# A change to a kernel

A Trainium2 kernel in Tile. Each change is traced through the code before it is run; then its result is given, and at the end why.

## The inputs

From the reference program:

~~~python
D_MODEL = 1024
BATCH = 1
SEQ = 1024
DEPTH = 1
DEC_BATCH = 8
DEC_SEQ = 8
PAST_LEN = 2048
PAGE_SIZE = 128
N_META = 16
D_FF = 2816
DN_DK = 128
DN_DV = 128
DN_HEADS = D_MODEL // DN_DV
DN_CONV = 4
DN_CHUNK = 64
SWA_HD = 128
SWA_HEADS = D_MODEL // SWA_HD
SWA_KV_HEADS = SWA_HEADS // 4
SWA_GROUP = SWA_HEADS // SWA_KV_HEADS
WINDOW = 128
SWA_BLOCK = 128
RMS_EPS = 1e-6
L2_EPS = 1e-6
DN_QK_W = DN_HEADS * DN_DK
DN_V_W = DN_HEADS * DN_DV
DN_CONV_W = 2 * DN_QK_W + DN_V_W
SWA_Q_W = SWA_HEADS * SWA_HD
SWA_KV_W = SWA_KV_HEADS * SWA_HD
IN_SIZES = (DN_CONV_W, DN_V_W, DN_HEADS, DN_HEADS, SWA_Q_W, SWA_KV_W, SWA_KV_W, D_MODEL, D_MODEL)
D_IN = sum(IN_SIZES)
kernel_name = 'hybrid_gdn_swa_macaron_step'
~~~

The reference program's inputs, by name, type and shape:

~~~text
x_prompt: float32 [1, 1024, 1024]
x_sample: float32 [8, 8, 1024]
state_dn_conv: float32 [1, 8, 3, 3072]
state_dn_ssm: float32 [1, 8, 8, 128, 128]
cache_swa_meta_k: float32 [1, 8, 16, 2, 128]
cache_swa_meta_v: float32 [1, 8, 16, 2, 128]
cache_swa_k: float32 [1, 8, 128, 2, 128]
cache_swa_v: float32 [1, 8, 128, 2, 128]
meta_tokens: float32 [16, 1024]
ffn1_norm_pre: float32 [1, 1024]
ffn1_norm_post: float32 [1, 1024]
ffn1_w_gate: float32 [1, 1024, 2816]
ffn1_w_up: float32 [1, 1024, 2816]
ffn1_w_down: float32 [1, 2816, 1024]
mix_norm_pre: float32 [1, 1024]
mix_norm_post: float32 [1, 1024]
w_in: float32 [1, 1024, 7696]
dn_conv_w: float32 [1, 4, 3072]
dn_a_log: float32 [1, 8]
dn_dt_bias: float32 [1, 8]
dn_norm_w: float32 [1, 128]
swa_sinks: float32 [1, 8]
w_out: float32 [1, 1024, 1024]
ffn2_norm_pre: float32 [1, 1024]
ffn2_norm_post: float32 [1, 1024]
ffn2_w_gate: float32 [1, 1024, 2816]
ffn2_w_up: float32 [1, 1024, 2816]
ffn2_w_down: float32 [1, 2816, 1024]
~~~

## The kernel

This version passes the check below. Parts that the changes do not touch are left out, as marked.

~~~python
import itertools
from contextlib import ExitStack
import numpy as np
import concourse.bass as bass
import concourse.tile as tile
from concourse import mybir
F32 = mybir.dt.float32
F32R = mybir.dt.float32r
BF16 = mybir.dt.bfloat16
AF = mybir.ActivationFunctionType
ALU = mybir.AluOpType
AX = mybir.AxisListType
# ... lines 13 to 16 left out
KD = D // P
# ... lines 18 to 22 left out
CHUNKS = [(0, 512), (512, 256), (768, 336)]
CW = 512
CHUNK_TILES = [(0, 1, 2, 3), (4, 5), (6, 7, 8)]
WHOLE = tuple((i, 0, n) for i, (_, n) in enumerate(CHUNKS))
PIECES = ((0, 0, 256), (0, 256, 256)) + WHOLE[1:]
WHERE = [(i, TILES[t][0] - CHUNKS[i][0]) for i in range(3) for t in CHUNK_TILES[i]]
def f32(ap):
    return ap.bitcast(F32)
class Ctx:
# ... lines 32 to 34 left out
    def name(self, s):
        self.n += 1
        return f"{s}_{self.n}"
    def pool(self, es, name, bufs=1, space=None, side="left"):
# ... lines 39 to 45 left out
        return es.enter_context(self.tc.tile_pool(name=name, **kw))
# ... lines 47 to 49 left out
def late_load(c, dst, src):
    c.tc.keep_in_program_order(c.nc.sync.dma_start(dst, src))
def bcast_rows(ap, n=P):
    return bass.AP(tensor=ap.tensor, offset=ap.offset, ap=[[0, n]] + [list(x) for x in ap.ap])
def rstd(c, pool, x, n, scale, eps, tag, dump=None, pin=lambda op: op):
# ... lines 55 to 58 left out
    c.squares.append(pin(nc.scalar.activation(dump[:n], x[:n], AF.Square, accum_out=r[:n])).ins)
    nc.gpsimd.tensor_scalar(out=r[:n], in0=r[:n], scalar1=scale, scalar2=eps, op0=ALU.mult, op1=ALU.add)
    c.factors.append(nc.gpsimd.tensor_tensor(out=r[:n], in0=r[:n], in1=c.mhalf[:n, 0:1], op=ALU.pow).ins)
    return r
def normed(c, pool, x, n, g, dump=None, pin=lambda op: op):
    r = rstd(c, pool, x, n, 1.0 / D, EPS, "n", dump, pin)
    pin(c.nc.vector.scalar_tensor_tensor(out=x[:n], in0=x[:n], scalar=r[:n, 0:1], in1=g[:n], op0=ALU.mult,
                                         op1=ALU.mult))
def pre_norm(c, pool, psum, x, out, n, g, evac):
# ... lines 68 to 76 left out
    evac(ps[:, :, :n])
    yield
def to_chunk(c, xT, t):
    col = WHERE[t][1]
    def evac(ps):
        n = ps.shape[2]
        for k in range(0, KD, 4):
            hi, lo = (x[:, k:k + 4, col:col + n] for x in xT)
            c.nc.scalar.copy(hi, ps[:, k:k + 4])
            c.nc.vector.tensor_tensor(out=lo, in0=ps[:, k:k + 4], in1=f32(hi), op=ALU.subtract)
    return evac
def mm3_steps(nc, ps, w, x, k_range, first=True, last=True):
    n = len(k_range)
    for i, (wh, wl, xh, xl) in enumerate((*w(k), *x(k)) for k in k_range):
        nc.tensor.matmul(ps, wh, xh, start=first and i == 0, stop=False)
        yield
        nc.tensor.matmul(ps, wh, xl, start=False, stop=False)
        yield
        nc.tensor.matmul(ps, wl, xh, start=False, stop=last and i == n - 1)
        yield
def mm3(*args):
    drain(mm3_steps(*args))
def drain(steps):
    for _ in steps:
        pass
def weave(*streams):
    order = sorted((a + (b - a) * (i + 0.5) / n, j) for j, (g, a, b, n) in enumerate(streams) for i in range(n))
    for _, j in order:
        next(streams[j][0], None)
    for g, *_ in streams:
        drain(g)
def chained(*gens):
    for g in gens:
        yield from g
def steps_of(g, n):
    return itertools.islice(g, n)
# ... lines 113 to 115 left out
class Ffn:
    def __init__(self, c, names, I, ntok, h_d, plain):
# ... lines 118 to 120 left out
        self.order = (plain[0], *(f for f in range(NF // 2) if f not in plain), plain[1])
        self.half = ntok // 2
        self.tail = self.half - 512
        self.parts = ((0, 256), (256, self.half))
        self.rows = [P] * 8 + [2 * self.tail]
        self.X = {p: [None, None] for p in range(1, 8)}
        self.st, self.ready, self.early, self.fin, self.late = {}, {}, {}, {}, iter(())
    def x_tiles(self, pool, p, parts):
        for i in parts:
            lo, hi = self.parts[i]
            self.X[p][i] = tuple(self.c.t(pool, [P, 4, hi - lo], F32R, tag=f"x{p}{i}{x}") for x in "hl")
    def place(self, psum, p, i, o, src, n):
# ... lines 133 to 136 left out
        hi, lo = (x[:, :, o:o + n] for x in self.X[p][i])
        nc.scalar.copy(hi, ps[:, :, :n])
        nc.vector.tensor_tensor(out=lo, in0=ps[:, :, :n], in1=f32(hi), op=ALU.subtract)
    def where(self, t):
        return (1, 256, self.tail) if t == 8 else (t % 4 // 2, t % 2 * P, P)
    def left(self, psum, x, t):
# ... lines 143 to 146 left out
    def right(self, pool, psum, x, y, t):
# ... lines 148 to 150 left out
        s = self.c.t(pool, [P, 512], tag="sum", bufs=2)[:n]
        op = lambda e, out, a, b, o: e.tensor_tensor(out=out, in0=a, in1=b, op=o)
        op(nc.vector, s, y1, y2, ALU.add)
        op(nc.vector, y1, x1, y1, ALU.subtract)
        op(nc.gpsimd, x1, s, x1, ALU.subtract)
        op(nc.gpsimd, x2, x2, x1, ALU.subtract)
# ... lines 157 to 159 left out
    def raw(self, kind, fs, names, pin=lambda op: op):
        b = [{} for _ in fs]
        for name in names:
            r, s = int(name[0]) - 1, int(name[1]) - 1
            if kind == "d":
                r, s = s, r
            for x, f in zip(b, fs):
                x[name] = self.c.t(self.rawp, [P, 512], tag="raw")
                pin(self.nc.sync.dma_start(x[name].rearrange("p (k t) -> p k t", t=P),
                                           self.src[kind][f + s * (NF // 2)][:, 4 * r:4 * r + 4]))
        return b
    def difference(self, b, name, x, y, pin=lambda op: op):
        if name not in b:
            b[name] = self.c.t(self.tp, [P, 512], tag="T")
            pin(self.nc.vector.tensor_tensor(out=b[name], in0=b[x], in1=b[y], op=ALU.subtract))
        return b[name]
    def w_op(self, b, p, key=None):
        if key in self.ready:
            return self.ready.pop(key)
        c, nc, made = self.c, self.nc, lambda *a: self.difference(b, *a)
        if p == 4:
            made("T1", "12", "11")
            s = made("T2", "22", "T1")
            nc.vector.tensor_tensor(out=s, in0=b["21"], in1=s, op=ALU.subtract)
        elif p == 7:
            s = made("T3", "22", "12")
        elif p == 5:
            s = made("T1", "12", "11")
        elif p == 6:
            made("T1", "12", "11")
            s = made("T2", "22", "T1")
        else:
            s = b[{1: "11", 2: "21", 3: "22"}[p]]
        return self.w_split(self.wp, s)
    def w_split(self, pool, s):
        hi, lo = (self.c.t(pool, [P, 512], F32R, tag=f"w{x}") for x in "hl")
        self.nc.scalar.copy(hi, s)
        self.nc.gpsimd.tensor_tensor(out=lo, in0=s, in1=f32(hi), op=ALU.subtract)
        return hi, lo
    def ahead(self, pool, tag):
        for kind in "gu":
            r = f32(self.c.t(pool, [P, KD, P], F32R, tag=tag))
            self.nc.sync.dma_start(r, self.src[kind][self.order[0]])
            r = r.rearrange("p k t -> p (k t)")
            for p, name in ((1, "11"), (2, "21")):
                b = {name: r[:, 512 * (p - 1):512 * p]}
                self.ready[self.order[0], kind, p] = self.w_op(b, p)
    def sixth_ahead(self):
        b, = self.raw("g", self.order[:1], ("11", "12", "22"), self.c.tc.keep_in_program_order)
        t = self.c.t(self.rawp, [P, 512], tag="raw")
        for out, x, y in ((t, b["12"], b["11"]), (b["22"], b["22"], t)):
            self.nc.vector.tensor_tensor(out=out, in0=x, in1=y, op=ALU.subtract)
        self.ready[self.order[0], "g", 6] = self.w_split(self.wp, b["22"])
    def view(self, ps, parts):
        return ps[:, 256 + self.parts[parts[0]][0]:256 + self.parts[parts[-1]][1]]
    def cols(self, a, parts):
        return a[:, self.parts[parts[0]][0]:self.parts[parts[-1]][1]]
    def product(self, ps, w, p, parts, first):
        for k in range(4):
            for a, b in FAST:
                for i in parts:
                    self.nc.tensor.matmul(self.view(ps, (i,)), w[a][:, k * P:(k + 1) * P], self.X[p][i][b][:, k, :],
                                          start=first and k + a + b == 0, stop=k == 3 and a == 1, skip_group_check=not first)
                yield
    def v(self, tag):
        return self.c.t(self.vp[tag], [P, self.half], tag=tag)
    def gate_up(self, f, kind, prods, b, parts=(0, 1), a_bank="A"):
        nc = self.nc
        st = self.st.setdefault((f, kind), {})
        for p in prods:
            w = self.w_op(b, p, (f, kind, p)) if (p, "w") not in st else st[p, "w"]
            if len(parts) == 1:
                st[p, "w"] = w
            bank = {1: a_bank, 2: a_bank, 6: "B", 7: "B", 4: "B", 5: "C", 3: "C"}[p]
            first = p not in (2, 3)
            if bank == "B" or first and bank not in st:
                st[bank] = self.c.t(self.pb[bank], [P, 1024], tag=bank)
            yield from self.product(st[bank], w, p, parts, first)
            ps, sl = self.view(st[bank], parts), lambda a: self.cols(a, parts)
            if p == 1:
                if "s" not in st:
                    st["s"] = self.v("s" + kind)
                nc.scalar.copy(sl(st["s"]), ps)
            elif p == 2:
                if kind == "g":
# ... lines 245 to 249 left out
                    nc.vector.tensor_tensor(out=h, in0=h, in1=ps, op=ALU.mult)
            else:
                out, x = {6: ("u2", "s"), 7: ("s", "u2"), 4: ("s", "s"), 3: ("u2", "u2"), 5: (None, None)}[p]
                if out:
                    if out not in st:
                        st[out] = self.v(out + kind)
# ... lines 256 to 262 stand in the diff
        c, nc = self.c, self.nc
        g, u = self.st[f, "g"], self.st[f, "u"]
        op = lambda out, x, y, o: nc.vector.tensor_tensor(out=out, in0=x, in1=y, op=o)
        stores = []
        def times(key):
            (nc.vector if f == self.order[-1] and key != "u3" else nc.gpsimd).tensor_tensor(out=g[key], in0=g[key], in1=u[key], op=ALU.mult)
            return g[key]
        def split(p, s):
            hs = c.t(self.hsp, [P, 2, self.half], F32R, tag="hs")
            if f == self.order[-1] and p not in (1, 4):
# ... lines 273 to 275 left out
            op(hs[:, 1], s, f32(hs[:, 0]), ALU.subtract)
            stores.append((self.h_d[f, p - 1].rearrange("p (x t) -> p x t", x=2), f32(hs)))
        def store(queue=nc.sync if f == self.order[-1] else nc.scalar):
# ... lines 279 to 283 left out
        h22 = times("u3")
# ... lines 285 to 302 left out
        op(s2, s1, h11, ALU.subtract)
# ... lines 304 to 307 left out
        op(s1, h12, s2, ALU.subtract)
# ... lines 309 to 313 left out
        op(h21, h11, h21, ALU.subtract)
# ... lines 315 to 330 left out
    def start(self, i, split):
        f = self.order[i]
        b = self.early.pop(f, None) or {k: {} if (f, k, 1) in self.ready else self.raw(k, (f,), ("11", "21"))[0]
                                        for k in "gu"}
        for parts in ((0,), (1,)) if split else ((0, 1),):
            for p in (1, 2):
                for kind in "gu":
                    yield from self.gate_up(f, kind, (p,), b[kind], parts, "A" if kind == "g" else "C")
        for kind in "gu":
            for key in ("A", "C", (1, "w"), (2, "w")):
# ... lines 341 to 354 stand in the diff
                        next(self.late)
    def values(self, hbp, group, p):
        hb = [self.c.t(hbp, [P, 2, self.half], F32R, tag="hb") for _ in group]
        for x, f in zip(hb, group):
            self.nc.sync.dma_start(f32(x), self.h_d[f, p - 1].rearrange("p (x t) -> p x t", x=2))
        return hb
    def turns(self, ds, items, parts):
        ps = {}
        for d in ds:
            self.psy.append(self.psy.pop(0))
            ps[d] = self.c.t(self.psy[-1], [P, 1024], tag="y")
        for j, (w, hb) in enumerate(items):
            for d in ds:
                for x, y in FAST:
                    for i in parts:
                        lo, hi = self.parts[i]
                        self.nc.tensor.matmul(self.view(ps[d], (i,)), w[x][:, d * P:(d + 1) * P], hb[:, y, lo:hi],
                                              start=j + x + y == 0, stop=j == len(items) - 1 and x == 1)
        for d in ds:
            yield d, self.view(ps[d], parts)
    def down(self, groups, accp, hbp, last_hbp=lambda hbp: hbp):
# ... lines 376 to 379 left out
        part = lambda p, d, parts: self.cols(acc[p][:, d], parts)
        both = (0, 1)
        for vi, group in enumerate(groups[:-1]):
            got, ahead = {}, iter(())
            if vi == 0:
                runs = (1, 2, 3, 6, 5, 7, 4)
                b = self.raw("d", group, ("11", "21"))
                got[1] = self.values(hbp, group, 1)
                for x, y in zip(b, self.raw("d", group, ("22", "12"))):
                    x.update(y)
            else:
                runs = (1, 6, 5, 2, 7, 4, 3)
                b = self.raw("d", group, ("11", "12", "22", "21"))
            for p in runs:
                if p in (6, 4):
                    for x in b:
                        self.difference(x, "T1", "12", "11", c.tc.keep_in_program_order if vi == 0 else lambda op: op)
# ... lines 397 to 399 left out
                w = [self.w_op(x, p) for x in b]
                items = list(zip(w, got.pop(p, None) or self.values(hbp, group, p)))
# ... lines 402 to 409 left out
        b = self.raw("d", group, ("11", "21", "12", "22"))
        first = [self.values(hbp, group, p) for p in (1, 2)]
# ... lines 412 to 416 left out
        def beside(n):
# ... lines 418 to 420 left out
        def block(q, column, hb, ds, parts):
            items = [(x, y) for row, h in zip("12", hb) for x, y in zip(w[row + column], h)]
            for d, v in self.turns(ds, items, parts):
                dve(part(q, d, parts), part(q, d, parts), v)
                yield
        for n, (q, column, ds) in enumerate((q, column, ds) for q, column in ((2, "1"), (3, "2"))
                                            for ds in (((0,), (1,)), ((2,), (3,)) if q == 2 else ((2, 3),))):
            beside(n)
            for d in ds:
                yield from block(q, column, first, d, both)
        second = [self.values(hbp2, group, p) for p in (8, 4)]
        beside(4)
        for i in range(2):
            for q, column in ((4, "1"), (5, "2")):
                for ds in ((0, 1), (2,), (3,)) if i == 0 and q == 4 and hbp2 is hbp else ((0,), (1,), (2,), (3,)):
                    yield from block(q, column, second, ds, (i,))
# ... lines 437 to 447 left out
    def end(self, psum, pool, t, finish):
# ... lines 449 to 453 left out
        next(self.fin[t])
# ... lines 455 to 462 left out
    def tail_steps(self, psum, pool, finish, what):
        for t in what:
            if t is None:
                pass
            elif isinstance(t, tuple):
                next(self.fin[t[0]], None)
# ... lines 469 to 486 left out
def ba_weights(c, pool, I):
    raw = c.t(pool, [P, KD, 16], tag="baraw", bufs=1)
    late_load(c, raw, I["w_ba"])
    w = c.t(pool, [P, KD, 32], F32R, tag="ba", bufs=1)
    c.nc.scalar.copy(w[:, :, 0:16], raw)
    c.nc.gpsimd.tensor_tensor(out=w[:, :, 16:32], in0=raw, in1=f32(w[:, :, 0:16]), op=ALU.subtract)
# ... lines 493 to 506 left out
    live = (r < 80)
    same = (seq[:, None] == seq[None, :]) & live[:, None] & live[None, :]
# ... lines 509 to 535 left out
class Mixer:
    def __init__(self, c, xT, I, O, es, ba_w):
        self.c, self.nc, self.xT, self.I, self.O, self.ba_w = c, c.nc, xT, I, O, ba_w
# ... lines 539 to 544 left out
        self.ek = ExitStack()
# ... lines 546 to 577 left out
        c, nc, I = self.c, self.nc, self.I
# ... lines 579 to 583 left out
        nc.gpsimd.memset(self.ones, 1.0)
    def k(self, col, w=P, n=P):
        c_ident = self.c.ident
        return c_ident[:n, :w] if col == C_IDENT else self.cst[:n, col - P:col - P + w]
    def ps(self, shape, tag, bufs=1):
        return self.c.t(self.psgu if tag == "gu" else self.psum, shape, tag=tag, bufs=None if tag == "gu" else bufs)
    def w_load(self, col, queue):
# ... lines 591 to 603 stand in the diff
    def proj_steps(self, col, evac, ntok=NTOK, order=WHOLE):
        w = self.ready.pop(col, None) or self.w_in(col)
        for piece in order:
            yield from self.proj_piece(w, piece, evac, ntok)
    def proj_piece(self, w, piece, evac, ntok):
        i, o, n = piece
        c0 = CHUNKS[i][0] + o
        n = min(n, ntok - c0)
        ps = self.ps([P, 512], "gu")
        yield from mm3_steps(self.nc, ps[:, :n], lambda k: (w[0][:, k], w[1][:, k]),
                             lambda k: tuple(x[:, k, o:o + n] for x in self.xT[i]), range(KD))
        evac(i, c0, n, ps)
# ... lines 616 to 620 left out
            for k in range(KD):
                for x in range(2):
                    nc.tensor.matmul(ps[:32, :n], w[:, k], self.xT[i][x][:, k, o:o + n], start=k + x == 0,
                                     stop=k + x == KD)
                    yield
            nc.scalar.copy(self.ba[:32, c0:c0 + n], ps[:32, :n])
    def before(self, rest):
# ... lines 628 to 640 stand in the diff
        pt = self.ps([P, 9, 16], "tr", 3)
        fold = c.t(tp, [32, 16], tag="fold")
        nc.vector.tensor_tensor(out=fold, in0=self.k(C_IDENT, 32, 32)[:, 0:16], in1=self.k(C_IDENT, 32, 32)[:, 16:32],
                                op=ALU.add)
        for t, (t0, n) in enumerate(TILES):
            nc.tensor.matmul(pt[:n, t, :], ba[:32, t0:t0 + n], fold, start=True, stop=True)
        bt = c.t(tp, [P, 9, 16], tag="bt")
# ... lines 648 to 659 left out
        c.tc.keep_in_program_order(nc.scalar.activation(ea, ea, AF.Exp))
        x, e, z, z2, p = w("x"), w("e"), w("z"), w("z2"), w("p")
        bc = lambda a: a.unsqueeze(1).to_broadcast([P, 9, H])
# ... lines 663 to 678 left out
        nc.vector.tensor_tensor(out=g8x, in0=g[:80, 8, :].unsqueeze(1).to_broadcast([80, 8, H]),
                                in1=self.smask[:80, 0:8].unsqueeze(2).to_broadcast([80, 8, H]), op=ALU.mult)
# ... lines 681 to 715 left out
    def conv_steps(self, j, pool, tag, bufs, out, order=WHOLE):
# ... lines 717 to 721 left out
        def evac(i, c0, n, ps):
            if i < 2:
                nc.scalar.copy(pc[:, 3 + c0:3 + c0 + n], ps[:, :n])
            else:
                e = 1024 - c0
                nc.scalar.copy(pc[:, 3 + c0:3 + 1024], ps[:, 0:e])
                nc.scalar.copy(pc[:, 0:3], ps[:, e + 77:e + 80])
                nc.scalar.copy(sv[:, :, 3:11], ps[:, e:e + 64].rearrange("p (s w) -> p s w", w=8))
                nc.scalar.copy(pc[:, M0C + 3:M0C + 19], ps[:, e + 64:e + 80])
        yield from self.proj_steps(j, evac, order=order)
        pool = pool()
        st = c.t(pool, [P, 27], tag="cst", bufs=2)
        nc.gpsimd.tensor_copy(st[:, 0:24].rearrange("p (s w) -> p s w", w=3), sv[:, :, 8:11])
        nc.gpsimd.tensor_copy(st[:, 24:27], pc[:, 1024:1027])
        nc.sync.dma_start(self.O["conv"][:, j, :], st)
# ... lines 737 to 752 left out
    def keys_conv(self, h, order=WHOLE):
        return self.conv_steps(8 + h, lambda: self.kpool, "cv", 4, self.x[h], order)
# ... lines 755 to 757 left out
    def decays(self, h):
        nc, dt = self.nc, self.x[h]["dt"]
        pin = self.c.tc.keep_in_program_order if h else lambda op: op
        pin(nc.gpsimd.tensor_tensor(out=dt[:, 0:8, :], in0=dt[:, 0:8, :],
                                    in1=self.k(C_MNEG).unsqueeze(1).to_broadcast([P, 8, P]), op=ALU.add))
# ... lines 763 to 767 left out
    def keys(self, h):
# ... lines 769 to 799 left out
        nc.vector.tensor_tensor(out=kt, in0=kt, in1=sd.unsqueeze(2).to_broadcast([P, 9, P]), op=ALU.mult)
# ... lines 801 to 820 left out
        for t0 in (0, 4, 8):
            products(t0)
            if t0 == 8:
                for store in ((self.dt_d[h][:, 0:8, :], dt[:, 0:8, :]), (self.dt_d[h][0:80, 8, 0:80], dt[0:80, 8, 0:80])):
                    c.tc.keep_in_program_order(nc.sync.dma_start(*store))
# ... lines 826 to 830 left out
    def all_keys(self):
        c = self.c
        with ExitStack() as ek:
# ... lines 834 to 836 left out
            with ExitStack() as eg:
                gates = self.gates(c.pool(eg, "gt", side="right"))
                drain(self.first[0])
                weave((chained(*self.first[1:]), 0, 1, 50), (steps_of(gates, 1), 0.05, 0.25, 1))
                fill = [self.keys_conv(h) for h in range(2, H)] + [*self.swa_q(0), *self.swa_q(1)]
                self.q1 = fill.pop()
                before = [(steps_of(gates, 1), 0.4, 0.6, 1), (gates, 0.98, 1, 1)]
                for h in range(H + 1):
                    if 0 < h < H - 1:
                        self.sums(h + 1)
                    if 0 < h < H:
                        before.append((self.decays(h), 0.5, 0.6, 1))
                    weave((fill[h], 0, 1, 73), *before)
                    if h == 0:
                        self.sums(0)
                        self.sums(1)
                        drain(self.decays(0))
                    if h < H:
                        this = self.keys(h)
                        before = [(steps_of(this, 3), 0.03, 0.25, 3), (this, 0.6, 1, 3)]
    def lane_solve(self, a, n, size, tmp):
        nc = self.nc
# ... lines 859 to 866 stand in the diff
        c, nc = self.c, self.nc
        a = c.t(pool, [P, 64, 64], tag="la")
        tmp = c.t(pool, [P, 1024], tag="ltmp")
        a8 = c.t(pool, [72, 16, 16], tag="la8")
        def load8():
            nc.gpsimd.memset(a8, 0.0)
            for s in range(8):
# ... lines 874 to 891 left out
    def swa_kv(self, pool, tmp):
        c, nc, O, I = self.c, self.nc, self.O, self.I
# ... lines 894 to 904 left out
        def tokens(kind, g, fm):
            gs = slice(g * P, (g + 1) * P)
            if kind == 0:
                for cols, k in ((slice(16, 144), fm[:, 0:1024].rearrange("p (t k) -> p t k", k=P)),
                                (slice(0, 16), fm[:, 1088:NTOK].unsqueeze(1).to_broadcast([P, 8, 16]))):
                    hi, lo = (x[:, g, :, cols] for x in self.kx)
                    nc.scalar.copy(hi, k)
                    nc.gpsimd.tensor_tensor(out=lo, in0=k, in1=f32(hi), op=ALU.subtract)
# ... lines 913 to 919 left out
            else:
                for t0 in (0, 4, 8):
# ... lines 922 to 925 left out
                    if t0 < 8:
                        hi, lo = (v[:, t0:t0 + n, gs] for v in self.vt)
                        nc.scalar.copy(hi, pt)
                        nc.vector.tensor_tensor(out=lo, in0=pt, in1=f32(hi), op=ALU.subtract)
# ... lines 930 to 932 left out
        before = iter(())
        for kind, g in ((0, 0), (0, 1), (1, 0), (1, 1)):
            fm = c.t(tmp, [P, NTOK], tag="fm", bufs=2)
            weave((self.proj_steps(40 + kind * 2 + g, lambda i, c0, n, ps: nc.scalar.copy(fm[:, c0:c0 + n], ps[:, :n])),
                   0, 1, 73), (before, 0.15, 0.95, 3))
            before = tokens(kind, g, fm)
        yield before
        gd = lambda ap: ap.rearrange("m g d -> m (g d)")
        for new, tail, meta, win, cache in ((ktok[:, 1], ktok[:, 0], O["p_meta_k"], O["p_win_k"], "k"),
# ... lines 942 to 945 left out
            c.tc.keep_in_program_order(nc.sync.dma_start(sw[:, 0:120], self.I["cache_swa_" + cache][0][:, 8:P]))
# ... lines 947 to 953 left out
        nc.vector.tensor_tensor(out=self.vm[32:48], in0=vm[32:48], in1=f32(self.vm[32:48]), op=ALU.subtract)
# ... lines 955 to 976 left out
    def swa_block(self, t, p, pool):
        c, nc = self.c, self.nc
        g = p // 2
        hs, cols = slice(2 * p, 2 * p + 2), slice(t * P, (t + 1) * P)
        q = c.t(pool, [P, 2, P], tag="qb", bufs=1)
        nc.sync.dma_start(q, self.q_d[hs, :, cols].rearrange("h p t -> p h t"))
# ... lines 983 to 985 left out
        nc.gpsimd.tensor_tensor(out=ql, in0=q, in1=f32(qh), op=ALU.subtract)
# ... lines 987 to 1002 left out
        nc.gpsimd.tensor_copy(m3[:, :, 0:3:2], meta.unsqueeze(2).to_broadcast([P, 2, 2, 16]))
        nc.gpsimd.tensor_tensor(out=m3[:, :, 1], in0=meta, in1=f32(m3[:, :, 0]), op=ALU.subtract)
        yield
        sg = c.t(pool, [P, 2, P], tag="sgb", bufs=2)
        nc.sync.dma_start(sg, self.sg_d[hs, :, cols].rearrange("h p t -> p h t"))
# ... lines 1008 to 1015 left out
        parts = [(own, t, "pto")]
        if t:
            parts.append((0, t - 1, "ptp"))
        for k1, tk, tag in parts:
# ... lines 1020 to 1024 left out
            nc.vector.tensor_tensor(out=pl, in0=pt[:, 0:2], in1=f32(ph), op=ALU.subtract)
            vh, vl = (v[:, tk, gs] for v in self.vt)
            ops += [(vh, ph), (vl, ph)]
            late.append((vh, pl))
# ... lines 1029 to 1032 left out
        for k, (v, p_) in enumerate(ops + late):
            nc.tensor.matmul(po[:, 0:2], v, p_, start=k == 0, stop=k == len(ops + late) - 1)
        nc.vector.scalar_tensor_tensor(out=sg, in0=sg, scalar=1.0, in1=po[:, 0:2], op0=ALU.add, op1=ALU.mult)
        nc.sync.dma_start(self.yw_d[hs, :, cols].rearrange("h p t -> p h t"), sg)
        yield
    def swa_blocks(self, pool):
        bl = [self.swa_block(t, p, pool) for p in range(4) for t in range(8)]
        part = lambda i, n: steps_of(bl[i], n) if 0 <= i < len(bl) else iter([None] * n)
        for i in range(len(bl) + 3):
            yield from part(i, 1)
            yield from part(i - 3, 1)
            yield from part(i - 2, 3)
    def swa_sample(self, g, pool, tmp):
        c, nc, I = self.c, self.nc, self.I
# ... lines 1047 to 1056 left out
        nc.scalar.copy(s[:, :, 152], self.sinkr[:, g:g + 1].to_broadcast([P, 2]))
        for half in range(2):
# ... lines 1059 to 1071 left out
        for half in range(2):
# ... lines 1073 to 1101 left out
    def window(self, pool, es):
        c = self.c
        self.hd, self.qep = {}, pool
        el = ExitStack()
        solve = iter(self.solve_steps(c.pool(el, "lanes", side="right")))
        n_solve = 14 + 62 + 4
        def solving(g, n, every):
            for i, _ in enumerate(g):
                if i % every == 0:
                    next(solve, lambda: None)()
                yield
        with ExitStack() as et:
            tmp = c.pool(et, "swat")
            kv = self.swa_kv(pool, tmp)
            left = next(kv)
            weave((solving(self.q1, 0, 6), 0, 1, 72), (left, 0.15, 0.95, 3))
            drain(kv)
        ss = [ExitStack(), ExitStack()]
        blocks = self.swa_blocks(pool)
        for p in range(4):
# ... lines 1122 to 1130 left out
            else:
                fill = solving(chained(*self.swa_q(2 * p + 2), *self.swa_q(2 * p + 3)), 0, 10)
            weave((fill, 0, 0.85 if p == 3 else 1, 146 if p == 3 else 289), (steps_of(blocks, 40 if p < 3 else 55), 0, 1, 40 if p < 3 else 55),
                  *side)
            for st in solve if p == 2 else ():
                st()
            if p > 1:
                ss[p - 2].close()
    def z_gate(self, h, pool, done=None):
        c, nc = self.c, self.nc
        Z = self.hd[h]["Z"] = c.t(pool, [P, 1088], tag="Z")
        def evac(first):
            def f(i, c0, n, ps):
                th = c.t(pool, [P, CW], tag="tz", bufs=2)
                nc.scalar.activation(th[:, :n], ps[:, :n], AF.Tanh, scale=0.5)
                nc.vector.scalar_tensor_tensor(out=Z[:, c0:c0 + n], in0=th[:, :n], scalar=1.0,
                                               in1=ps[:, :n] if first else Z[:, c0:c0 + n], op0=ALU.add, op1=ALU.mult)
# ... lines 1148 to 1157 stand in the diff
    def qv_steps(self, h, pool):
        x = self.hd[h] = {}
        yield from self.conv_steps(h, lambda: self.hq, "qv", 2, x)
        yield from self.conv_steps(16 + h, lambda: self.hq, "cv", 1, x)
    def solves8(self, pool):
        c, nc = self.c, self.nc
        self.r8 = c.t(pool, [80, H, 80], tag="r8")
# ... lines 1165 to 1176 left out
    def prep(self, h, g, pool):
        c, nc = self.c, self.nc
        T = lambda shape, tag, bufs=None, dt=F32: c.t(pool, shape, dt, tag=tag, bufs=bufs)
        x = self.hd[h]
        ts = range(4 * g, 4 * g + 4)
        cols = slice(4 * g * P, (4 * g + 4) * P)
# ... lines 1183 to 1186 left out
        for half in range(2):
# ... lines 1188 to 1192 left out
        nc.sync.dma_start(kf, self.kf_d[h][:, cols].rearrange("p (t k) -> p t k", k=P))
# ... lines 1194 to 1205 left out
        for i, t in enumerate(ts):
            nc.tensor.transpose(pt[:, i, :], x["cv"][:, t * P:(t + 1) * P], self.k(C_IDENT))
        for i, t in enumerate(ts):
# ... lines 1209 to 1217 left out
        self.squares(h, cq, [x["qv"][:, t * P:(t + 1) * P] for t in ts], pool)
        yield
        pk = self.ps([P, 4, P], "tr")
        for i, t in enumerate(ts):
            nc.tensor.matmul(pk[:, i, :], kf[:, i, :], x["qv"][:, t * P:(t + 1) * P], start=True, stop=True)
        for i, t in enumerate(ts):
# ... lines 1224 to 1226 left out
    def squares(self, h, cq, tiles, pool):
# ... lines 1228 to 1230 left out
        for i, q in enumerate(tiles):
# ... lines 1232 to 1235 left out
    def prep8(self, h, pool):
        c, nc, I = self.c, self.nc, self.I
        T = lambda shape, tag, bufs=None, dt=F32: c.t(pool, shape, dt, tag=tag, bufs=bufs)
# ... lines 1239 to 1246 left out
        def masked(ss):
            for s in ss:
                c.tc.keep_in_program_order(nc.scalar.activation(kds[:, s], kd[:80], AF.Copy,
# ... lines 1250 to 1253 left out
        for half in range(2):
# ... lines 1255 to 1257 left out
        self.squares(h, cq, [kq], pool)
# ... lines 1259 to 1275 left out
    def chain(self, h, pool):
        c, nc = self.c, self.nc
        T = lambda shape, tag, bufs=None, dt=F32: c.t(pool, shape, dt, tag=tag, bufs=bufs)
# ... lines 1279 to 1313 left out
        x["on"].append((self.on8, 8, 1, 64))
        nc.gpsimd.tensor_tensor(out=s0, in0=s0, in1=self.csx[:, :, h].unsqueeze(2).to_broadcast([P, 8, P]), op=ALU.mult)
        yield
        for t in range(8):
# ... lines 1318 to 1348 left out
            if t % 4 == 3:
                x["on"].append((on, t - 3, 4, P))
            if t in (1, 3):
                half = t // 2
                pu = self.ps([P, 4, P], "on")
# ... lines 1354 to 1361 left out
    def emit(self, h, pool):
# ... lines 1363 to 1365 left out
        for on, t0, n, w in x["on"]:
            pt = self.ps([P, 4, P], "on")
# ... lines 1368 to 1372 left out
            cols = slice(t0 * P, t0 * P + n * w)
            yw = self.c.t(pool, [P, 512], tag="yw", bufs=1)
            nc.sync.dma_start(yw[:, :n * w], self.yw_d[h][:, cols])
            nc.gpsimd.tensor_tensor(out=Z[:, cols], in0=Z[:, cols], in1=yw[:, :n * w], op=ALU.add)
            nc.sync.dma_start(self.y_d[t0][h], Z[:, cols])
            yield
    def heads(self, pool, mg):
        def early(h):
            yield from self.prep8(h, pool)
            yield from self.prep(h, 0, pool)
        def early0():
            prep = self.prep(0, 0, pool)
            yield from steps_of(prep, 1)
            yield from steps_of(prep8, 1)
            self.solves8(pool)
            yield from prep
            yield from prep8
        z0 = self.z_gate(0, pool)
        prep8 = self.prep8(0, pool)
        weave((steps_of(z0, 72), 0, 1, 72), (early0(), 0.7, 1, 8))
        for h in range(H):
            streams = [(self.chain(h, pool), 0, 1, 29), (self.prep(h, 1, pool), 0, 0.35, 5)]
            if h:
                streams += [(self.emit(h - 1, pool), 0, 0.2, 3)]
            if h < H - 1:
                if h:
                    streams += [(self.qv_steps(h + 1, pool), 0, 0.5, 145), (self.z_gate(h, pool), 0.5, 1, 145)]
                else:
                    streams += [(self.qv_steps(1, pool), 0, 0.55, 145), (z0, 0.55, 1, 73)]
                streams += [(early(h + 1), 0.75 if h else 0.8, 1, 8)]
            else:
                out = self.emit(h, pool)
                streams += [(self.z_gate(H - 1, pool, mg.load_w), 0, 0.95, 145), (steps_of(out, 2), 0.6, 1.15, 2)]
# ... lines 1406 to 1412 stand in the diff
        self.all_keys()
        self.ek.close()
        with ExitStack() as e:
            self.psum = c.pool(e, "psswa", space=PSUM)
            self.window(c.pool(e, "swa"), es)
        with ExitStack() as e:
# ... lines 1419 to 1422 left out
class Merge:
    def __init__(self, c, m, I, h1_d, h2_d, gain, xp, es):
        self.c, self.nc, self.m, self.I, self.h1_d, self.h2_d, self.gain = c, c.nc, m, I, h1_d, h2_d, gain
        self.xp, self.es = xp, es
        self.tr, self.w = {}, {}
    def load_w(self, i):
# ... lines 1429 to 1444 stand in the diff
    def pair_mm(self, ps, yh, half):
        hs = slice(half * 512, half * 512 + 512)
        for k in range(KD):
            for x in range(2):
                self.nc.tensor.matmul(ps, yh[:, k, :], self.w[k][x][:, hs], start=k + x == 0, stop=k + x == KD)
                yield
    def split(self, yh, yl, ks, n, pin=lambda op: op):
        pin(self.nc.scalar.copy(yh[:, ks, :n], f32(yl)[:, ks, :n]))
        pin(self.nc.vector.tensor_tensor(out=yl[:, ks, :n], in0=f32(yl)[:, ks, :n], in1=f32(yh)[:, ks, :n],
                                         op=ALU.subtract))
    def mm(self, ps, yh, yl, half, n, ks, first=True, last=True):
        hs = slice(half * 512, half * 512 + 512)
        return mm3_steps(self.nc, ps[:n], lambda k: (yh[:, k, :n], yl[:, k, :n]),
                         lambda k: (self.w[k][0][:, hs], self.w[k][1][:, hs]), ks, first, last)
    def begin(self):
        c, nc = self.c, self.nc
        self.first = c.pool(self.es, "mo1")
        yh = c.t(self.first, [P, H, P], F32R, tag="yh")
# ... lines 1463 to 1465 left out
        self.split(yh, yl, ks, P, c.tc.keep_in_program_order)
        yield
        self.ps0 = [self.m.ps([P, 512], "gu") for _ in range(2)]
        for ks in (range(6), range(6, H - 1)):
            for half in range(2):
                yield from self.mm(self.ps0[half], yh, yl, half, P, ks, ks.start == 0, False)
        self.y0 = yh, yl
    def begin_last(self, y):
        c, nc = self.c, self.nc
        yh, yl = self.y0
        nc.scalar.copy(yh[:, H - 1], y)
        nc.vector.tensor_tensor(out=yl[:, H - 1], in0=y, in1=f32(yh)[:, H - 1], op=ALU.subtract)
        yield
        for half in range(2):
# ... lines 1480 to 1486 stand in the diff
        t0 = TILES[t][0]
        res = c.t(pool, [P, D], tag="res")
        nc.sync.dma_start(res[:n], self.h1_d[t0:t0 + n])
        post_add(c, pool, o, n, self.gain("mix_norm_post", pool), res, dump)
        nc.sync.dma_start(self.h2_d[t0:t0 + n], o[:n])
        normed(c, pool, o, n, self.gain("ffn2_norm_pre", pool), res)
# ... lines 1493 to 1496 left out
    def feed(self, t):
        if t in (4, 5):
            return self.f2.right(self.pool, self.f2.ptr, self.o[t - 4], self.o[t], t), 5
        return self.f2.left(self.f2.ptr, self.o[t], t), 2
    def rest(self):
# ... lines 1502 to 1507 left out
        yield from right(pool, self.f2.ptr, x2, self.o[6], 6)
        yield from self.feed(3)[0]
        yield from right(pool, self.f2.ptr, x8, y8, 8)
        yield from right(pool, self.f2.ptr, self.o[3], self.o[7], 7)
# ... lines 1512 to 1524 left out
    def tile_(self, t, yh, yl, n, o):
        c, pool = self.c, self.pool
        if t == 4:
            both = [c.t(self.psum, [P, 512], tag="dn", bufs=2) for _ in range(2)]
            for ks in (range(H - 1), range(H - 1, H)):
                for half in range(2):
                    yield from self.mm(both[half], yh, yl, half, n, ks, ks.start == 0, ks.stop == H)
                    if ks.stop == H:
                        self.nc.scalar.copy(o[:n, half * 512:(half + 1) * 512], both[half])
        for half in range(2) if t != 4 else ():
            ps = c.t(self.psum, [P, 512], tag="dn", bufs=2)
            if n == 64:
                yield from self.pair_mm(ps, yh, half)
                self.nc.scalar.copy(o[:, half * 512:(half + 1) * 512], ps)
                continue
            yield from self.mm(ps, yh, yl, half, n, range(KD))
# ... lines 1541 to 1546 left out
    def run(self, f2, es):
# ... lines 1548 to 1551 left out
        pso = ExitStack()
        self.psum = c.pool(pso, "pso", space=PSUM, side="right")
        order = (0, 4, 1, 5, 2, 8, 6, 3, 7)
        y = self.load(order[1])
        self.finish(0, P, self.o0, c.t(self.pool, [P, H, P], F32R, tag="yh").rearrange("p h t -> p (h t)"))
        for i in range(1, 9):
            if i == 5:
                f2.ahead(self.pool, "yl")
            now, y = y, self.load(order[i + 1]) if i < 8 else None
            done = []
            if i > 1 and order[i - 2] != 6:
                g, n = self.feed(order[i - 2])
                done = [(g, 0.6, 0.95, n)]
            o = c.t(*((self.first, [P, H, P], F32R, "yh") if i % 3 == 0 else (self.pool, [P, H, P], F32R, "o")))
            weave((self.tile_(order[i], *now, f32(o).rearrange("p h t -> p (h t)")), 0, 1, 33 if order[i] == 8 else 49), *done)
        pso.close()
def body(tc, I, O):
    nc = tc.nc
    with ExitStack() as es:
        es.enter_context(tc.manual_schedule(engines={mybir.EngineType.PE}))
# ... lines 1572 to 1574 left out
        ex, em, ew, e1 = ExitStack(), ExitStack(), ExitStack(), ExitStack()
        c.squares, c.factors = [], []
# ... lines 1577 to 1580 left out
        c.half = c.t(cp, [P, 16], tag="half")
# ... lines 1582 to 1595 left out
        ea, ea1, eb, ep = ExitStack(), ExitStack(), ExitStack(), ExitStack()
# ... lines 1597 to 1599 left out
        f1.open_sums(ea, "left")
# ... lines 1601 to 1604 left out
        def tiles_in():
            order, xs = (0, 1, 2, 3, -8, 4, 5, 6, 7, 8), {}
            flat = I["x_sample"].rearrange("b s d -> (b s) d")
            h = NTOK // 2 - 512
            def load(t):
                x = xs[t] = c.t(xin, [P, D], tag=f"x{t}" if t in order[:5] else "x", bufs=1 if t in order[:5] else 2)
                if abs(t) < 8:
                    nc.sync.dma_start(x, I["x_prompt"][0, t * P:(t + 1) * P, :])
                elif t < 0:
                    nc.sync.dma_start(x[:h], flat[:h])
                else:
                    nc.sync.dma_start(x[:64 - h], flat[h:])
# ... lines 1617 to 1619 left out
            def norm(t, pin=lambda op: op):
                normed(c, xin, xs[t], h if abs(t) == 8 else P, gains["ffn1_norm_pre"], pin=pin)
            load(0)
            load(1)
            f1.early[f1.order[0]] = {kind: f1.raw(kind, f1.order[:1], ("11", "21"))[0] for kind in "gu"}
            for t in order[2:7]:
# ... lines 1626 to 1628 left out
            for j, t in enumerate(order):
                if j == 1:
                    yield from steps_of(g := f1.left(ptr, xs[t], t), 1)
                    next(g)
                    norm(2, c.tc.keep_in_program_order)
                    norm(3, c.tc.keep_in_program_order)
                    yield
                elif t in order[:5]:
                    yield from f1.left(ptr, xs[t], abs(t))
                else:
                    yield from f1.right(xin, ptr, xs[-8 if t == 8 else t - 4], xs[t], t)
                    if j + 2 < len(order):
                        load(order[j + 2])
                if 1 < j and j + 2 < len(order):
                    norm(order[j + 2])
        tr = tiles_in()
        drain(steps_of(tr, 4))
        first = f1.start(0, True)
        weave((steps_of(first, 48), 0, 1, 48), (steps_of(tr, 6), 0.25, 1, 6))
        weave((first, 0, 1, 49), (steps_of(tr, 10), 0.1, 0.9, 10))
        weave((f1.start(1, False), 0, 1, 49), (steps_of(tr, 10), 0.1, 0.9, 10))
        drain(tr)
        f1.sixth_ahead()
        ea1.close()
        f1.rawp = c.pool(ea, "raw", bufs=8)
        f1.tp = c.pool(ea, "T", bufs=3)
        f1.pb["B"] = c.pool(ea, "pb", bufs=2, space=PSUM, side="right")
        f1.open_rest(ea, "left")
        f1.up(2)
        drain(f1.late)
# ... lines 1659 to 1665 left out
        er = ExitStack()
        f1.rawp = c.pool(er, "raw", bufs=10, side="right")
        def last_hbp(_):
# ... lines 1669 to 1673 left out
        def finish1(t, n, ps, pool, psum):
# ... lines 1675 to 1680 left out
            yield from pre_norm(c, pool, psum, y, f1.left_over(t, res), n, gain("mix_norm_pre", pool),
                                lambda ps: to_chunk(c, uT[WHERE[t][0]], t)(ps))
        dn = f1.down(GROUPS, [(accp, (1, 2, 5, 7, 3, 6, 4))], hbp, last_hbp)
        drain(steps_of(dn, 28 * 2))
        ba_w = ba_weights(c, nrm, I)
        drain(steps_of(dn, 28 * 2))
        gain("ffn1_norm_post", nrm)
        gain("mix_norm_pre", nrm)
        drain(steps_of(dn, 8))
# ... lines 1690 to 1693 left out
        weave((dn, 0, 1, 17), ends(0, 1, None, None, None, (0,), (0,), 2, (1,), (1,), 3, None, None, (2,), (2,), 4))
        eb.close()
        for i in (1, 2):
            xp.append(c.pool(ex, f"xT{i}", side="right"))
# ... lines 1698 to 1719 left out
        first = f2.start(0, True)
        rest = mg.rest()
# ... lines 1722 to 1731 left out
        drain(f2.late)
# ... lines 1733 to 1755 left out
        def last_tiles(pool):
            g, state = gain("ffn2_norm_post", pool), {}
            for h, t in ((h, t) for h in range(2) for t in (6, 8, 7)):
                n, cols = f2.rows[t], slice(512 * h, 512 * h + 512)
# ... lines 1760 to 1785 left out
        drain(steps_of(dn, 28 * 4))
        gain("ffn2_norm_post", nrm)
        drain(steps_of(dn, 10))
# ... lines 1789 to 1794 left out
        drain(last)
# ... lines 1796 to 1824 left out
def kernel(**inputs):
# ... lines 1826 to 1829 left out
    I = {k: nc.dram_tensor(f"in_{k}_dram", a.shape, mybir.dt.from_np(a.dtype), kind="ExternalInput").ap()
# ... lines 1831 to 1841 left out
~~~

## The check

Each version is built for the chip and then run in the instruction-level simulator with its race detector on. The run must end, and the outputs must be finite and agree with the reference within bounds. A version can fail by a data race, a semaphore race, a deadlock, NaN or inf, wrong values, a read of memory that it has not written, or a refusal by the build. The simulator fills memory that was never written with NaN and refuses most reads of bytes that still belong to an earlier tile. Tile gives a tile its slot at its first write; tiles of one tag take their slots in the order in which the code first writes them, while other ready work may be reordered; a deadlock over slots is found when the kernel is built. The race detector takes semaphore waits and drains, with what follows from them, as order. Queue order serves between TensorE's matmuls and transposes, except in the row-tile case below; on another engine it does not order a compute instruction's write after an earlier compute instruction's read, whatever the distance. It also counts as data races, when nothing orders them, two engines on one PSUM bank and 32-partition quadrant, reads included; two matmuls from different row tiles of one tiling mode into one bank and quadrant; and two Pool instructions in which different Q7 cores both read or both write the same 16 partitions, the cores being counted from each operand's start partition. A wait on an engine's compute instruction covers its earlier compute instructions. Most reads of SBUF or PSUM bytes last written under another tensor's name are refused, padding included.

## Change 1, to the kernel above

~~~diff
--- before.py
+++ after.py
@@ -256,7 +256,8 @@
                     nc.vector.tensor_tensor(out=st[out], in0=st[x], in1=ps, op=ALU.add)
                 if p == 7:
                     st["u3"] = self.v("u3" + kind)
-                    nc.vector.tensor_tensor(out=st["u3"], in0=st["s"], in1=self.view(st["C"], parts), op=ALU.add)
+                    st["third"] = nc.vector.tensor_tensor(out=st["u3"], in0=st["s"], in1=self.view(st["C"], parts),
+                                                          op=ALU.add).ins
             if len(parts) == 2 and p != 6:
                 next(self.late, None)
     def hidden(self, f):
@@ -341,14 +342,19 @@
                 self.st[f, kind].pop(key, None)
     def up(self, started):
         for i, f in enumerate(self.order):
+            blocks = {}
             for kind in "gu":
-                b, = self.raw(kind, (f,), ("11", "12", "22", "21"))
+                b, = blocks.get(kind) or self.raw(kind, (f,), ("11", "12", "22", "21"))
                 for p in (6, 5, 7, 4, 3) if i < started else (1, 6, 5, 7, 2, 4, 3):
                     drain(self.gate_up(f, kind, (p,), b))
                     if kind == "g" and p in (7, 4, 3):
                         key = {7: "u3", 4: "s", 3: "u2"}[p]
                         st = self.st[f, kind]
                         self.nc.scalar.activation(st[key], st[key], AF.Silu)
+                    if i == 0 and kind == "g" and p == 7:
+                        blocks["u"] = self.raw("u", (f,), ("11", "12", "22", "21"))
+                        with self.c.tc.issue_after(st["third"]):
+                            self.ready[f, "u", 6] = self.w_op(blocks["u"][0], 6)
                     if kind == "u" and p == 7 and i < started or p == 2 and kind == "u":
                         drain(self.late)
                         self.late = self.hidden(f)
@@ -591,13 +597,14 @@
         raw = self.c.t(self.wraw, [P, KD, P], tag="raw")
         queue.dma_start(raw, self.I["w_in"][col])
         return raw
-    def w_in(self, col, raw=None):
+    def w_in(self, col, raw=None, low=None):
         c, nc = self.c, self.nc
+        low = low or nc.gpsimd
         raw = raw or self.w_load(col, nc.sync)
         hi = c.t(self.wp, [P, KD, P], F32R, tag="wh")
         lo = c.t(self.wp, [P, KD, P], F32R, tag="wl")
         nc.scalar.copy(hi, raw)
-        nc.gpsimd.tensor_tensor(out=lo, in0=raw, in1=f32(hi), op=ALU.subtract)
+        low.tensor_tensor(out=lo, in0=raw, in1=f32(hi), op=ALU.subtract)
         return hi, lo
     def proj(self, *args, **kw):
         drain(self.proj_steps(*args, **kw))
@@ -628,13 +635,14 @@
         self.x = [{} for _ in range(H)]
         self.ba = self.c.t(self.pcp, [P, PADW + 3], tag="pc", bufs=3)
         raw = [self.w_load(8 + h, self.nc.scalar) for h in range(2)]
-        self.ready = {8: self.w_in(8, raw[0])}
-        tc = self.c.tc
-        with tc.issue_after(self.c.squares[-2]), tc.issue_after(self.c.factors[-2]):
-            self.ready[9] = self.w_in(9, raw[1])
+        self.ready = {8: self.w_in(8, raw[0], self.nc.vector)}
         first = self.ba_steps(), self.keys_conv(0, PIECES), self.keys_conv(1, PIECES)
-        for streams in rest:
-            weave((chained(*(steps_of(g, m) for g, m in zip(first, (16, 24, 24)))), 0, 1, 64), *streams)
+        for j, (order, streams) in enumerate(zip(((0, 1, 0, 1), (2, 2, 0), (1, 2)), rest)):
+            count = [(16, 24, 24)[i] for i in order]
+            weave((chained(*(steps_of(first[i], n) for i, n in zip(order, count))), 0, 1, sum(count)), *streams)
+            if not j:
+                with self.c.tc.issue_after(self.c.squares[-4]):
+                    self.ready[9] = self.w_in(9, raw[1], self.nc.vector)
         self.first = first
     def gates(self, tp):
         c, nc, I, ba, kp = self.c, self.nc, self.I, self.ba, self.kp
@@ -859,8 +867,9 @@
         def step(j):
             w = size - 1 - j
             t = tmp[:n, 0:j * w].rearrange("p (r c) -> p r c", c=w)
-            nc.vector.tensor_tensor(out=t, in0=a[:n, 0:j, j:j + 1].to_broadcast([n, j, w]),
-                                    in1=a[:n, j:j + 1, j + 1:size].to_broadcast([n, j, w]), op=ALU.mult)
+            pin = self.c.tc.keep_in_program_order if size > 16 else lambda op: op
+            pin(nc.vector.tensor_tensor(out=t, in0=a[:n, 0:j, j:j + 1].to_broadcast([n, j, w]),
+                                    in1=a[:n, j:j + 1, j + 1:size].to_broadcast([n, j, w]), op=ALU.mult))
             nc.vector.tensor_tensor(out=a[:n, 0:j, j + 1:size], in0=a[:n, 0:j, j + 1:size], in1=t, op=ALU.add)
         return [lambda j=j: step(j) for j in range(1, size - 1)]
     def solve_steps(self, pool):
@@ -1148,10 +1157,17 @@
             return f
         if done:
             ws = self.w_in(24 + h), self.w_in(44 + h)
+            beside = iter(())
             for i in (2, 0, 1):
-                for w, first in zip(ws, (True, False)):
-                    yield from self.proj_piece(w, WHOLE[i], evac(first), 1088)
-                done(i)
+                for j, _ in enumerate(chained(*(self.proj_piece(w, WHOLE[i], evac(first), 1088)
+                                                for w, first in zip(ws, (True, False))))):
+                    if j >= 14 and j % 4 == 2:
+                        next(beside, None)
+                    yield
+                drain(beside)
+                beside = done(i)
+                next(beside)
+            self.left = beside
         else:
             yield from self.proj_steps(24 + h, evac(True), ntok=1088)
             yield from self.proj_steps(44 + h, evac(False), ntok=1088)
@@ -1406,7 +1422,7 @@
                 begin = mg.begin()
                 streams += [(steps_of(begin, 1), 0.6, 0.6, 1)]
             weave(*streams)
-        weave((begin, 0, 1, 42), (out, 0.1, 0.2, 1))
+        weave((begin, 0, 1, 42), (out, 0.1, 0.2, 1), (self.left, 0.15, 0.5, 4))
         drain(mg.begin_last(self.hd[H - 1]["Z"][:, 0:P]))
     def run(self, mg, es):
         c = self.c
@@ -1429,16 +1445,20 @@
         c, nc = self.c, self.nc
         parts = new_chunk(c, self.xp[i], i)
         ks = ((2, 3, 4, 5), (6, 7), (0, 1))[i]
-        flat = [x.rearrange("p k t -> p (k t)") for x in parts]
+        flat, loaded = [x.rearrange("p k t -> p (k t)") for x in parts], []
         for j, k in enumerate(ks):
             wh, wl = (x[:, j * D:(j + 1) * D] for x in flat)
             raw = f32(c.t(self.m.wraw, [P, KD, P], F32R, tag="raw")).rearrange("p k f -> p (k f)")
             nc.sync.dma_start(raw, self.I["w_out"][:, k, :])
+            self.w[k] = wh, wl
+            loaded.append((raw, wh, wl))
+        yield
+        for raw, wh, wl in loaded:
             for q in range(2):
                 cols = slice(q * D // 2, (q + 1) * D // 2)
-                nc.scalar.copy(wh[:, cols], raw[:, cols])
+                c.tc.keep_in_program_order(nc.scalar.copy(wh[:, cols], raw[:, cols]))
                 nc.gpsimd.tensor_tensor(out=wl[:, cols], in0=raw[:, cols], in1=f32(wh[:, cols]), op=ALU.subtract)
-            self.w[k] = wh, wl
+                yield
     def pair(self, yh, yl):
         self.nc.scalar.copy(yh[:, :, :64], f32(yl)[:, :, :64])
         self.nc.vector.tensor_tensor(out=yh[:, :, 64:], in0=f32(yl)[:, :, :64], in1=f32(yh)[:, :, :64], op=ALU.subtract)
@@ -1480,7 +1500,7 @@
             drain(self.mm(self.ps0[half], yh, yl, half, P, range(H - 1, H), False, True))
         self.o0 = f32(c.t(self.first, [P, H, P], F32R, tag="yh")).rearrange("p h t -> p (h t)")
         for half in range(2):
-            nc.scalar.copy(self.o0[:, half * 512:half * 512 + 512], self.ps0[half])
+            nc.vector.tensor_copy(self.o0[:, half * 512:half * 512 + 512], self.ps0[half])
         yield
     def finish(self, t, n, o, dump):
         c, nc, pool = self.c, self.nc, self.pool
~~~

### Trace

1. The diff, hunk by hunk.
- `gate_up`: the DVE add writing `u3` has its instruction kept as `st["third"]`.
- `up`: for `i == 0`, after gate product 7, the four up blocks are loaded (tag `raw`) and `w_op(..., 6)` runs early (tags `T`, `wh`, `wl`).
- `w_in`: the low-part subtract takes a chosen engine, Pool by default.
- `before`: columns 8 and 9 split on DVE; projection pieces are regrouped over the rounds; `ready[9]` is made after round 0.
- `lane_solve`: a pin on the multiply when `size > 16`.
- `z_gate`, `heads`, `load_w`: `load_w` becomes a generator, stepped beside the projections; the rest of it is `self.left`.
- `begin_last`: the PSUM evacuation moves from ACT to DVE.

2. `st["third"]`. `tensor_tensor(...).ins` has the same form as `c.factors.append(nc.gpsimd.tensor_tensor(...).ins)`. At the hook, `st` was bound to `self.st[f, kind]` in the Silu branch of the same trip (kind "g", p 7), and `gate_up` has just set the key there. The name resolves.

3. `up`, raw slots. `f1.rawp = c.pool(ea, "raw", bufs=8)`. The gate takes four (11, 12, 22, 21) and the early up load takes four: 8 of 8. No release is needed for these. `b, = blocks.get(kind) or ...` unpacks the one-element list, so the up pass later uses the very dict that `w_op` filled. No stall on `raw`.

4. `up`, slots of tag `T`. The pool is `f1.tp = c.pool(ea, "T", bufs=3)`, and `difference` allocates one tile per name not already in the dict. Trip i = 0 with started = 2 has p in (6, 5, 7, 4, 3).
- g6: the key is in `ready` from `sixth_ahead`, so `w_op` returns before any `made`. No `T`.
- g5: `made("T1", "12", "11")` gives gT1. One slot.
- g7: `made("T3", "22", "12")` gives gT3. Two slots.
- Hook, u6: `made("T1", ...)` gives uT1, the third slot; then `made("T2", "22", "T1")` gives uT2, a fourth tile.
- g4: `made("T1", ...)` finds gT1; `made("T2", "22", "T1")` gives gT2, a fifth tile.

5. Can uT2 get a slot? gT3 is read only by the two instructions of `w_split` for g7 (ACT copy, Pool subtract); no later product uses T3. Its slot comes free once these end, and uT2 takes it. gT1 cannot be that slot, since g4 still reads it. Held now: gT1, uT1, uT2. The build proceeds to gT2.

6. Can gT2 get a slot? Each holder in turn.
- gT1: its last reader is the instruction that writes gT2, `tensor_tensor(out=b["T2"], in0=b["22"], in1=b["T1"])`. It cannot be released before that instruction runs, and that instruction needs the slot.
- uT2: the same dict serves u4, where `s = made("T2", ...)` returns uT2 and `tensor_tensor(out=s, in0=b["21"], in1=s)` rewrites it. It is held until the split of u4.
- uT1: u5 does `s = made("T1", "12", "11")`, which returns the existing tile, then `w_split(self.wp, s)`. It is held until the split of u5.
So all three slots wait on something at or after g4.

7. Could u5's split run ahead of g4 and free uT1? `w_split` allocates `hi, lo` with tags `wh`, `wl` in `self.wp`. Tiles of one tag are first written in code order: g7, u6, g4, g3, (u6 taken from `ready`), u5. The `wh` of u5 therefore follows the `wh` of g4, whose `nc.scalar.copy(hi, s)` reads gT2 after its in-place subtract. Also PE is under `manual_schedule`, so u5's product follows g4's product. The cycle is: gT2 needs a slot; the earliest slot is uT1's; uT1 needs u5's split; u5's split needs g4's `wh`; g4's `wh` needs gT2.

8. Does the old code avoid this? Before, gate needed gT1, gT3, gT2: exactly three. Then uT1 and uT2 were made after g4 had finished with gT1. The limit of 3 was enough; with two up tiles put between gT3 and gT2 it is not. Nor does `issue_after` matter: it adds an ordering edge behind `u3`, which g7 has already issued. Lines such as `open_rest` are left out, but the printed `bufs=3` is set in this phase and nothing printed resets it before `f1.up(2)`.

9. `before`, for completeness. Round 0 takes ba, keys 0, ba, keys 0 (16+24+16+24 = 80); round 1 takes keys 1 twice and keys 0; round 2 takes keys 0 and keys 1. `first[2]` first runs in round 1, after `ready[9]` is set, so `self.ready.pop(9)` finds it. Round 0 now reads columns 256..511 of chunk 0; what fills columns 384..511 first is set by the streams in `rest`, on lines left out, so this stays open. DVE subtracting two SBUF operands is legal.

10. `lane_solve`. The pin keeps a DVE multiply in its program place; operands are unchanged. `size > 16` selects the 64-wide solve. Nothing alters in memory.

11. `load_w`. Yields: one after the loads, then two per k. For i = 1, `ks = (6, 7)`: one step by `next(beside)`, then four, matching the 4 given with `self.left`. `begin` runs 36 steps over `range(6)`, then 6 steps for k = 6 and 42 in all; `self.left` ends by 0.5 of the weave, before step 36. k = 7 is read in `begin_last`, after the weave. Each `wh`, `wl` is written before its first read in code. The `wraw` slot count is left out.

12. `begin_last`. `nc.vector.tensor_copy` from PSUM fp32 to SBUF: the Trainium skill's page on PSUM allows VectorE reads of any dtype, and the same instruction writes SBUF. Tile orders it after the matmuls on that bank. It closes.

13. Weighing. The open points in steps 9 and 11 are only possible faults. The `T` slots of steps 4 to 7 close a cycle on every schedule, at build time, in the first trip of `f1.up(2)`: three slots, four tiles that must be live together (gT1, uT1, uT2, gT2). The forecast is a slot deadlock found when the kernel is built.

Verdict before the run: it deadlocks (chance of passing: 5 in 100).

### Result

The version deadlocked.

~~~text
DeadlockException: Deadlock detected!
Tile T_170_902 (needed by I-903, InstTensorTensor from kernel.py::174) is waiting for a slot of tag 'T' of pool 'T' (bufs=3); all of that tag's slots are held by T_153_820, T_166_894, T_167_896.
Tile raw_218_1304 (needed by I-1305, InstDMACopy from kernel.py::168) is waiting for a slot of tag 'raw' of pool 'raw' (bufs=8); all of that tag's slots are held by raw_149_789, raw_150_791, raw_163_888, raw_164_890, raw_194_1130, raw_195_1132, raw_196_1134, raw_197_1136.
If the tiles on a line above must be live at the same time, raise bufs= for their tag or give some of them another tag.
  line 1853, in kernel: with tile.TileContext(nc, schedule_with_timeline_sim=True) as tc:
~~~

## Why change 1 failed

Another version passed the same check. Against the failing version:

~~~diff
--- before.py
+++ after.py
@@ -227,7 +227,10 @@
         nc = self.nc
         st = self.st.setdefault((f, kind), {})
         for p in prods:
-            w = self.w_op(b, p, (f, kind, p)) if (p, "w") not in st else st[p, "w"]
+            with ExitStack() as behind:
+                if (p, kind, f) == (6, "u", self.order[0]):
+                    behind.enter_context(self.c.tc.issue_after(self.st[f, "g"]["third"]))
+                w = self.w_op(b, p, (f, kind, p)) if (p, "w") not in st else st[p, "w"]
             if len(parts) == 1:
                 st[p, "w"] = w
             bank = {1: a_bank, 2: a_bank, 6: "B", 7: "B", 4: "B", 5: "C", 3: "C"}[p]
@@ -342,19 +345,14 @@
                 self.st[f, kind].pop(key, None)
     def up(self, started):
         for i, f in enumerate(self.order):
-            blocks = {}
             for kind in "gu":
-                b, = blocks.get(kind) or self.raw(kind, (f,), ("11", "12", "22", "21"))
+                b, = self.raw(kind, (f,), ("11", "12", "22", "21"))
                 for p in (6, 5, 7, 4, 3) if i < started else (1, 6, 5, 7, 2, 4, 3):
                     drain(self.gate_up(f, kind, (p,), b))
                     if kind == "g" and p in (7, 4, 3):
                         key = {7: "u3", 4: "s", 3: "u2"}[p]
                         st = self.st[f, kind]
                         self.nc.scalar.activation(st[key], st[key], AF.Silu)
-                    if i == 0 and kind == "g" and p == 7:
-                        blocks["u"] = self.raw("u", (f,), ("11", "12", "22", "21"))
-                        with self.c.tc.issue_after(st["third"]):
-                            self.ready[f, "u", 6] = self.w_op(blocks["u"][0], 6)
                     if kind == "u" and p == 7 and i < started or p == 2 and kind == "u":
                         drain(self.late)
                         self.late = self.hidden(f)
~~~

The change calls `self.w_op(blocks["u"][0], 6)` for the first block straight after gate product 7, before gate products 4 and 3. Tag `T` has `f1.tp = c.pool(ea, "T", bufs=3)`. Gate product 5 makes T1 and product 7 makes T3; the early call then makes T1 and T2 of the up block; gate product 4 needs T2 of the gate.

Gate T3 is free after its split, so the up T2 can take its slot. Gate T2 finds three holders: the gate's T1, which its own subtract reads, and the up block's T1 and T2, kept in the dict for products 5 and 4. Those follow gate product 4, whose `wh` comes before theirs in its tag, so the circle closes.

The message gives this count: T_170_902 waits behind T_153_820, T_166_894 and T_167_896, likely gate T2 behind gate T1 and up T1, T2. The waiting `raw` load is likely a consequence.

The rule is Tile's: tiles of one tag take their slots in code order of first writes, and hold them until their last use.

The repair deletes the early load and split from `up`, and hangs `issue_after` on the ordinary product 6 in `gate_up`. Up T1 and T2 are then written after the gate's, which fits in three slots. This cures the fault: the order behind `third` is kept and no extra tile is live.

On a chip. The build stops while the instructions are being ordered, so no program exists and nothing reaches a chip.

The trace in hindsight. Steps 4 to 7 decided it: the three holders and the waiting tile match the message in number and in order of creation.

One step has false words, and one has words that are too wide. Step 9: "round 1 takes keys 1 twice and keys 0" is wrong; `(2, 2, 0)` indexes `self.ba_steps()` at 0, so the round takes keys 1 twice and ba. Step 3: "No stall on `raw`" holds for the first 8 tiles only; the message shows a later load, raw_218_1304, waiting with all 8 slots held.

Step 8 leaned on left-out lines for the pool, steps 9 and 11 for the streams in `rest` and the `wraw` count. The passing version keeps the changes of steps 9 to 12, so the check settles those doubts in the simulator.

To carry over. When a preparation step is moved ahead in code and caches its intermediate tiles for later products, count the tiles of its tag that stay live together against `bufs`, including those that the overtaken steps still have to make.
